# A change to a kernel

A Trainium2 kernel in raw Bass. Each change is traced through the code before it is run; then its result is given, and at the end why.

## The inputs

From the reference program:

~~~python
D_MODEL = 1024
BATCH = 1
SEQ = 512
DEPTH = 1
DEC_BATCH = 1
DEC_SEQ = 32
PAST_LEN = 256
CHUNK = 64
Q_BLOCK = 128
HEAD_DIM = 64
N_HEADS_A = 8
N_HEADS_B = 8
WIDTH_A = N_HEADS_A * HEAD_DIM
WIDTH_B = N_HEADS_B * HEAD_DIM
IDX_HEADS = 8
IDX_DIM = 64
TOPK_MAX = 256
ROPE_THETA = 500000.0
EPS = 1e-6
NEG_INF = -1e30
D_IN = 4 * WIDTH_A + IDX_HEADS * IDX_DIM + IDX_DIM + IDX_HEADS + 4 * WIDTH_B + 2 * D_MODEL
kernel_name = "dsa_stickbreaking_gated_hybrid_step"
_drawn_inputs = setup_inputs
def setup_inputs(seed: int = 0) -> dict:
    key = jax.random.key(seed)
    ks = jax.random.split(key, 16)
    nrm = lambda k, shape, scale: jax.random.normal(k, shape, jnp.float32) * scale
    return {
        "x_prompt": nrm(ks[0], (BATCH, SEQ, D_MODEL), 1.0),
        "x_sample": nrm(ks[1], (DEC_BATCH, DEC_SEQ, D_MODEL), 1.0),
        "cache_a_k": nrm(ks[2], (DEPTH, DEC_BATCH, PAST_LEN, N_HEADS_A, HEAD_DIM), 1.0),
        "cache_a_v": nrm(ks[3], (DEPTH, DEC_BATCH, PAST_LEN, N_HEADS_A, HEAD_DIM), 1.0),
        "cache_idx_k": nrm(ks[4], (DEPTH, DEC_BATCH, PAST_LEN, IDX_DIM), 1.0),
        "cache_b_k": nrm(ks[5], (DEPTH, DEC_BATCH, PAST_LEN, N_HEADS_B, HEAD_DIM), 1.0),
        "cache_b_v": nrm(ks[6], (DEPTH, DEC_BATCH, PAST_LEN, N_HEADS_B, HEAD_DIM), 1.0),
        "norm_g": 1.0 + nrm(ks[7], (DEPTH, D_MODEL), 0.02),
        "w_in": nrm(ks[8], (DEPTH, D_MODEL, D_IN), D_MODEL ** -0.5),
        "q_norm_g": 1.0 + nrm(ks[9], (DEPTH, HEAD_DIM), 0.02),
        "k_norm_g": 1.0 + nrm(ks[10], (DEPTH, HEAD_DIM), 0.02),
        "idx_k_norm_g": 1.0 + nrm(ks[11], (DEPTH, IDX_DIM), 0.02),
        "w_a_out": nrm(ks[12], (DEPTH, WIDTH_A, D_MODEL), WIDTH_A ** -0.5),
        "w_b_out": nrm(ks[13], (DEPTH, WIDTH_B, D_MODEL), WIDTH_B ** -0.5),
        "w_o": nrm(ks[14], (DEPTH, D_MODEL, D_MODEL), D_MODEL ** -0.5),
    }
def setup_inputs(seed=0):
    import zlib
    import numpy as np
    out = dict(_drawn_inputs(seed))
    spreads = {}
    factors = {'cache_b_k': 3.033, 'norm_g': 2.844, 'q_norm_g': 8.0, 'idx_k_norm_g': 2.759}
    for name, (base, spread) in spreads.items():
        noise = np.random.default_rng([zlib.crc32(name.encode()), seed]).standard_normal(out[name].shape)
        drawn = base * np.exp(spread * noise) if base else spread * noise
        out[name] = __import__('jax').numpy.asarray(drawn.astype(out[name].dtype))
    for name, factor in factors.items():
        out[name] = (out[name] * factor).astype(out[name].dtype)
    return out
~~~

## The kernel

This version passes the check below. Parts that the changes do not touch are left out, as marked.

~~~python
from contextlib import ExitStack
import numpy as np
import concourse.bass as bass
from concourse import mybir
F32 = mybir.dt.float32
F32R = mybir.dt.float32r
BF16 = mybir.dt.bfloat16
ALU = mybir.AluOpType
ACT = mybir.ActivationFunctionType
AX = mybir.AxisListType
P = 128
D = 1024
KC = D // P
SEQ, DEC, PAST = 512, 32, 256
NT = SEQ + DEC
HALF_NT = NT // 2
H, HD = 8, 64
PAIRS = H // 2
W = H * HD
EC = W // P
CHUNK = 64
TOPK_P = min(256, SEQ // 4)
TOPK_S = min(256, (PAST + DEC) // 4)
SKEYS = PAST + DEC
KEYS = SEQ + SKEYS
EPS = 1e-6
NEG = -1e30
TAKEN = -3e38
ROT = HD // 4
HR = ROT // 2
UC = 256
TILES = [(0, P), (P, P), (2 * P, P), (3 * P, P), (SEQ, DEC)]
QA, KA, VA, UA, QI = (W * i for i in range(5))
KI = QI + W
WI = KI + HD
QB = WI + H
KB, VB, UB = QB + W, QB + 2 * W, QB + 3 * W
GA = QB + 4 * W
GB = GA + D
KW = HD + H
FIRST = KW + W
FIRST_AT = NT + 1
CHUNK_COLS = FIRST_AT + FIRST
QOFF = {3: 0, 2: 512, 0: 896, 1: 1024}
PACK = 1280
KIND = {"vb": "tm", "ka": "tm", "qa": "tm", "va": "tm", "kb": "fm", "qb": "fm", "ub": "fm", "ua": "fm"}
COL = {"vb": VB, "kb": KB, "qb": QB, "ka": KA, "qa": QA, "va": VA, "ua": UA, "ub": UB}
# ... lines 48 to 58 stand in the diff
U = {name: i for i, (name, _) in enumerate(UNITS)}
GROUPS = []
FIRST_GROUP, LAST_GROUP = {}, {}
for _u in range(GROUPED):
    FIRST_GROUP[_u] = len(GROUPS)
    if UNITS[_u][1] == "tm":
        GROUPS += [(_u, t) for t in ((0, 1, 2, 3) if UNITS[_u][0][2] == "1" else (4, 0, 1, 2, 3) if _u else (0, 1, 4, 2, 3))]
    else:
        GROUPS += [(_u, (f, h)) for f in range(UC // P) for h in range(2)]
    LAST_GROUP[_u] = len(GROUPS) - 1
def sample_group(u):
    first = u - int(UNITS[u][0][2])
    return FIRST_GROUP[first] + (2 if first == 0 else 0)
def tile_group(name, t):
    if t == 4:
        return sample_group(U[name])
    return FIRST_GROUP[U[name]] + t + (1 if name[2] == "0" and U[name] else 0)
def groups_of(*names):
    return [g for n in names for g in range(FIRST_GROUP[U[n]], LAST_GROUP[U[n]] + 1)]
STEPS = [(p, blocks) for p in range(PAIRS) for blocks in ((3,), (2,), (1, 0))]
N_STEPS = len(STEPS) + 1
BLOCK_COL = {3: 0, 2: 0, 1: 0, 0: 256}
DOT_FILL = groups_of("vb1")[3:] + groups_of("ka0")
DOTS_PER_FILL = 4
# ... lines 83 to 90 stand in the diff
Q_SQUARE, Q_ROTATE = 16, 22
def b_fill(t):
# ... lines 93 to 99 stand in the diff
    return t % 3 == 2 or t == len(STEPS)
def step_blocks(t):
    return STEPS[t][1] if t < len(STEPS) else ("s",)
def step_width(t):
    return SKEYS if t == len(STEPS) else sum(P * (i + 1) for i in step_blocks(t))
def turned_cols(t):
    return 128 * (step_blocks(t)[0] + 1) if step_blocks(t)[0] != 1 else 384
def turned_at(blocks, i, j):
    return P * j if len(blocks) == 1 else {(0, 0): 0, (1, 0): P, (1, 1): 2 * P}[(i, j)]
BANK = []
for _g in range(len(GROUPS)):
    if _g in DOT_FILL:
        BANK.append((6, 7, 4, 5)[DOT_FILL.index(_g) % 4])
    elif _g in PRE_B:
        BANK.append((6, 7, 2, 3)[PRE_B.index(_g) % 4])
    elif _g in B_FILL:
        BANK.append((7, 2, 3)[B_FILL.index(_g) % 3])
# ... lines 117 to 124 stand in the diff
def outs_by(act, g):
    return sum(1 for k in range(g + 1) if ON_ACT[k] == act)
def bank_before(g):
    for p in range(g - 1, -1, -1):
        if BANK[p] == BANK[g]:
            return p
    return None
def unit_cols(u):
    return 2 * EC * P if UNITS[u][1] == "mix" else KC * UC
def raw_count(u):
    return 16 * (u // 2 + 1)
def direct_index(u):
    return sum(kind not in ("fast", "out", "last") for _, kind in UNITS[:u])
def fast_index(u):
    return sum(kind == "fast" for _, kind in UNITS[:u])
def big_index(u):
    return sum(kind != "mix" for _, kind in UNITS[:u])
ITEMS = ([("iq", p) for p in range(PAIRS)] + [("ik", 0), ("is", 0)]
         + [("ak", p) for p in range(PAIRS)] + [("ks", 0)]
         + [("aq", p) for p in range(PAIRS)] + [("qs", 0)])
I_ITEMS = range(0, 6)
K_ITEMS = range(6, 11)
Q_ITEMS = range(11, 16)
ITEM_BANK = [n % 6 for n in range(len(ITEMS))]
SCORED = [3, 2, 1, "s"]
SUM_FIRST = 6
DOTS = [(h, b) for b in SCORED[:3] for h in range(H)] + [(0, "s"), (4, "s")]
DOT_BANKS = 4
ROUNDS = {3: TOPK_P // 8, 2: TOPK_P // 8, 1: TOPK_P // 8, "s": TOPK_S // 8}
MIX_BANK = [4, 0, 4, 0, 4, 0, 4, 0]
OUT_BANK = [4, 5, 6, 7]
FORMS = {"b11": 0, "t1": 1, "t3": 2, "t2": 3, "t4": 4, "b22": 5, "b21": 6}
QUAD = {"b11": 0, "b12": 1, "b22": 2, "b21": 3}
# ... lines 158 to 160 left out
PRODUCTS = [("p1", "b11", "x11", "a"), ("p5", "t1", "s1", "b"), ("p6", "t2", "s2", "a"), ("p3", "b22", "s4", "b"),
            ("p7", "t3", "s3", "a"), ("p2", "b21", "x12", "c"), ("p4", "t4", "x22", "a")]
AT = {n: k + 1 for k, (n, _, _, _) in enumerate(PRODUCTS)}
SUM_STEPS = (1, 3, 5)
OUTS = D // UC
K_HALVES = ((0, 1, 4, 5), (2, 3, 6, 7))
M_FORMS = ("s1", "s2", "s4", "s3")
# ... lines 168 to 182 left out
def summed_at(pair, form):
    return len(M_FORMS) * pair + M_FORMS.index(form) + 1
# ... lines 185 to 187 left out
def build(nc, x_kw_qi, cache_a_k, cache_a_v, cache_idx_k, cache_b_k, cache_b_v, q_norm_g, k_norm_g,
# ... lines 189 to 191 left out
    with ExitStack() as ctx:
# ... lines 193 to 217 left out
        tm = by(5, sb("tm", 5 * D)[:, :])
# ... lines 219 to 289 left out
        for k, n in enumerate(("s1", "s2", "s4")):
            s_hi[n] = by(KC // 2, sb_at(f"{n}_hi", half_x, F32R, at_tm + 8 * k * half_x)[:, :])
            s_lo[n] = by(KC // 2, sb_at(f"{n}_lo", half_x, F32R, at_tm + 8 * k * half_x + 4 * half_x)[:, :])
        s_sum = {n: by(KC // 2, v) for n, v in (("s1", wk_flat[:, 4096:4096 + half_x]),
                                                ("s2", wk_flat[:, 4096 + half_x:4096 + 2 * half_x]),
                                                ("s4", q_flat[:, PAIRS * NT:PAIRS * NT + half_x]),
                                                ("s3", q_flat[:, PAIRS * NT + half_x:PAIRS * NT + 2 * half_x]))}
        assert at_tm + 24 * half_x <= at_wk
        for n, c, h in (("x11", 0, 0), ("x12", 4, 0), ("s3", 0, 1), ("x22", 4, 1)):
# ... lines 299 to 306 left out
        s_raw = {n: by(KC // 2, sb_at(f"m{n}_sum", half_x, F32, at_tm + 8 * k * half_x + 4 * half_x)[:, :])
                 for k, n in ((1, "s2"), (2, "s4"))}
# ... lines 309 to 352 left out
        def wview(buf, uu):
            return by(2 * EC if UNITS[uu][1] == "mix" else KC, half_of(buf, uu))
        def half_of(buf, uu):
            n, kind, d = unit_cols(uu), UNITS[uu][1], UNITS[uu][0][3:]
# ... lines 357 to 361 left out
        def m_block(part, block_, k):
            if block_ in ("s1", "s3"):
                return ((s1_hi, s1_lo) if block_ == "s1" else (s3_hi, s3_lo))[part][k]
            if block_ in ("s2", "s4"):
# ... lines 366 to 368 left out
        def m_sum(form, k):
            if form in ("s1", "s3"):
                return (s1_sum if form == "s1" else s3_raw)[k]
# ... lines 372 to 389 left out
        def group_out_wait(eng, g):
            eng.wait_ge(group_act if ON_ACT[g] else group_dve, outs_by(ON_ACT[g], g))
        def gates_counted(d, f):
            return 2 * (d - EARLY_GATES) + f + 1
        block = ctx.enter_context(nc.Block())
        @block.sync
        def _(sp):
            def load_unit(name):
                uu = U[name]
                if uu >= 2 and UNITS[uu - 2][1] == "fast":
                    sp.wait_ge(f_lo_done, len(PARTS) * (fast_index(uu - 2) + 1))
                elif uu >= 2:
                    sp.wait_ge(w_lo, direct_index(uu - 2) + 1)
                    if UNITS[uu - 2][1] == "tm":
                        sp.wait_ge(group_done, sample_group(uu - 2) + 1)
                src = w_mixes[int(name[3:])] if UNITS[uu][1] == "mix" else w_units[big_index(uu)]
                sp.dma_start(half_of(raw, uu), src).then_inc(raw_ready[uu % 2], 16)
            def load_out(o):
                uu = U[f"out{o}"]
                if o == 0:
                    sp.wait_ge(f_lo_done, len(PARTS) * len(FAST))
# ... lines 411 to 444 left out
            group_out_wait(sp, LAST_GROUP[U["vb1"]])
# ... lines 446 to 453 left out
            group_out_wait(sp, LAST_GROUP[U["kb1"]])
# ... lines 455 to 460 left out
            for name in ("ua0", "ua1", "va0", "va1"):
# ... lines 462 to 465 left out
            load_unit("gate0")
            sp.wait_ge(pv_done, N_STEPS)
            sp.dma_start(vals[:, 4:6, :], rows_p(cache_a_v)).then_inc(cache_av_in, 16)
            load_unit("gate1")
            group_out_wait(sp, LAST_GROUP[U["va1"]])
# ... lines 471 to 475 left out
            for name, _ in UNITS[U["gate2"]:U["mix2"]]:
                load_unit(name)
            load_out(0)
            for name, _ in UNITS[U["mix2"]:U["mix6"]]:
# ... lines 480 to 499 left out
        def _(pe):
# ... lines 501 to 576 left out
            def group(g):
                uu, part = GROUPS[g]
                if UNITS[uu][1] == "tm" and part == 4:
                    for u in (uu, uu + 1):
                        pe.wait_ge(raw_ready[u % 2], raw_count(u))
                elif g == (tile_group(UNITS[uu][0], 0) if UNITS[uu][1] == "tm" else FIRST_GROUP[uu]):
# ... lines 583 to 585 left out
                if bank_before(g) is not None:
                    group_out_wait(pe, bank_before(g))
                bank = ps[:, BANK[g], :]
                if UNITS[uu][1] == "tm" and part == 4:
# ... lines 590 to 599 left out
                for c in range(KC):
                    if g == 0:
                        pe.wait_ge(xn_lo, c + 1)
                    for a, b in PASSES:
                        w = wview(wpart[b], uu)[:, c, :]
                        if UNITS[uu][1] == "tm":
# ... lines 606 to 613 left out
            def unit(name):
                for g in groups_of(name):
# ... lines 616 to 621 left out
            for g in groups_of("vb0"):
# ... lines 623 to 642 left out
            for g in groups_of("vb1")[:3]:
# ... lines 644 to 657 left out
            def z(t):
# ... lines 659 to 663 left out
                if t < len(STEPS) and t % 3 == 0:
                    group_out_wait(pe, FIRST_GROUP[U[f"qb{t // 6}"]] + 2 * (t // 3 % 2) + 1)
# ... lines 666 to 730 left out
            for t in range(N_STEPS + 2):
# ... lines 732 to 734 left out
                if t >= 2:
                    if t == 2:
                        group_out_wait(pe, max(g for g in range(B_FILL[0]) if BANK[g] == 6))
                        pe.wait_ge(cache_bv_in, 16)
                        group_out_wait(pe, LAST_GROUP[U["vb1"]])
# ... lines 740 to 747 left out
            group(POST_B[0])
# ... lines 749 to 751 left out
            for bank in (2, 3):
                group_out_wait(pe, max(g for g in B_FILL if BANK[g] == bank))
# ... lines 754 to 756 left out
            group(POST_B[1])
# ... lines 758 to 760 left out
            for g in POST_B[2:]:
# ... lines 762 to 779 left out
                                                 skip_group_check=True)
                else:
                    for p in range(PAIRS):
                        for r in range(2):
                            last = pe.matmul(ps[DEC * p:DEC * p + DEC, bank + r, 0:SKEYS], qP[HD * r:HD * r + HD, p, SEQ:NT],
                                             kT[HD * r:HD * r + HD, p, SEQ:KEYS], start=True, stop=True,
                                             skip_group_check=True)
                last.then_inc(lg_done, 1)
            def gate(d, f, halves=(0, 1)):
                uu = U[f"gate{d}"]
                if f == 0:
                    pe.wait_ge(w_lo, direct_index(uu) + 1)
                for h in halves:
                    k = 0
                    for c in range(KC):
                        for a, b in PASSES:
                            mm = pe.matmul(ps[:, 2 * f + h, 0:HALF_NT], wview(wpart[b], uu)[:, c, P * f:P * f + P],
                                           xpart[a][:, c, halved(h)], start=(k == 0), stop=(k == 23))
                            k += 1
                if halves[-1] == 1:
                    mm.then_inc(gates_done, 1)
            def weigh_a(t):
                if t == 0:
                    group_out_wait(pe, LAST_GROUP[U["va0"]])
                    group_out_wait(pe, A_FILL[1])
                if t == 2 * 3:
                    group_out_wait(pe, LAST_GROUP[U["va1"]])
                if t == len(STEPS):
                    pe.wait_ge(cache_av_in, 16)
                    group_out_wait(pe, LAST_GROUP[U["va1"]])
                if t >= 3 and t % 3 == 0:
                    pe.wait_ge(av_out, t // 3)
                weigh_pair(t, probT, pt_out, av_done)
# ... lines 813 to 820 stand in the diff
                        turn(2 * d - 2 + k, prob, p_done, pt_out, pt_done)
                    if k == 1 and d >= 1:
                        pe.wait_ge(mx_done, 2 * d + 1)
                    if k == 1 and d >= 1 and ends_pair(2 * d - 2):
# ... lines 825 to 831 stand in the diff
                        weigh_a(t)
            gate(EARLY_GATES, 0, (1,))
            turn(N_STEPS - 1, prob, p_done, pt_out, pt_done)
            gate(EARLY_GATES, 1, (0,))
            weigh_a(N_STEPS - 1)
            gate(EARLY_GATES, 1, (1,))
            def weights_of(i, form, part):
                o = QUARTER * FORMS[form]
                return by(KC // 2, (slots_hi, slots_lo)[part][i % 2][:, o:o + QUARTER])
            def fast_gate(i):
                banks = FAST_BANKS[i % 2]
                for n, form, block_, b in PRODUCTS:
                    part = [form in p for p in PARTS].index(True)
                    pe.wait_ge(f_lo_done, len(PARTS) * i + part + 1)
                    if n == "p1":
                        if i >= 2:
                            pe.wait_ge(f_act, 4 * (i - 2) + 4)
                        else:
                            pe.wait_ge(gates_sig, 1)
                    elif n == "p5":
                        if i == 0:
                            pe.wait_ge(s_low, 3)
                        if i >= 2:
                            pe.wait_ge(f_dve, 3 * (i - 2) + 1)
                        else:
                            pe.wait_ge(gates_sig, 2)
                    elif n == "p6":
                        pe.wait_ge(f_act, 4 * i + 1)
                    elif n == "p3":
                        pe.wait_ge(f_act, 4 * i + 2)
                    elif n == "p7":
                        pe.wait_ge(f_act, 4 * i + 3)
                        if i == 0:
# ... lines 865 to 879 left out
            for i in range(len(FAST)):
# ... lines 881 to 884 left out
            def mix(d):
                uu = U[f"mix{d}"]
                pe.wait_ge(w_lo, direct_index(uu) + 1)
                if d == 0:
                    pe.wait_ge(f_dve, 3 * len(FAST))
                elif d == 1:
                    pe.wait_ge(f_act, 4 * len(FAST))
# ... lines 892 to 905 left out
            for d in range(D // P):
# ... lines 907 to 914 left out
            pe.wait_ge(mix_used, D // P - 1)
            pe.wait_ge(m_lo, D // P - 1)
# ... lines 917 to 919 left out
            pe.wait_ge(m_lo, D // P)
# ... lines 921 to 923 left out
            def out(o):
                banks = OUT_BANKS[o % 2]
                for n, form, block_, b in PRODUCTS:
                    part = [form in p for p in PARTS].index(True)
                    pe.wait_ge(y_lo_done, len(PARTS) * (o - 1) + (0, 2, 3, 1)[part] + 1)
                    if n == "p1":
                        if o >= 2:
                            pe.wait_ge(y_added, taken_by(o - 1, -1))
                        else:
                            pe.wait_ge(mix_used, D // P)
# ... lines 934 to 957 left out
        def _(act):
# ... lines 959 to 963 left out
            def w_high(name):
                uu = U[name]
                act.wait_ge(raw_ready[uu % 2], raw_count(uu))
                if uu >= 2:
                    v = uu - 2
                    kind, d = UNITS[v][1], UNITS[v][0][3:]
                    if v < GROUPED:
                        act.wait_ge(group_done, LAST_GROUP[v] + 1)
                    elif kind == "fast":
                        act.wait_ge(f_done, len(PRODUCTS) * (len(FAST) - 1))
# ... lines 974 to 1037 left out
            def evacuate(g):
                uu, part = GROUPS[g]
                name = UNITS[uu][0]
                act.wait_ge(group_done, g + 1)
                bank = ps[:, BANK[g], :]
                if UNITS[uu][1] == "fm":
                    f, h = part
                    dst = (kT if name[0] == "k" else qP)[:, 2 * int(name[2]) + f, halved(h)]
                    act.activation(dst, bank[:, 0:HALF_NT], ACT.Copy,
                                   scale=1.0 if name[0] == "k" else HD ** -0.5).then_inc(group_act, 1)
                    return
                t, n = part, TILES[part][1]
                c, wide = UC * int(name[2]), W if part == 4 else UC
                if name[0] == "v":
                    dst = vals[0:n, t if t < 4 else 6, c:c + wide]
                else:
                    c += W if name[:2] == "ka" else 0
                    dst = tm[0:n, t, c:c + wide]
                if g == FIRST_GROUP[U["va0"]]:
                    act.wait_ge(st_vb, 32)
                if g == FIRST_GROUP[U["ka0"]]:
                    act.wait_ge(st_ki, 32)
                if t == 4:
                    for q in range(4):
                        ins = act.activation(dst[:, P * q:P * (q + 1)], bank[DEC * q:DEC * q + DEC, 0:P], ACT.Copy)
                else:
                    ins = act.activation(dst, bank[0:n, 0:UC], ACT.Copy)
                ins.then_inc(group_act, 1)
            def sigmoid_u(g):
                k = U_GROUPS.index(g)
                act.wait_ge(group_done, g + 1)
                if k >= 1:
                    group_out_wait(act, U_GROUPS[k - 1])
                act.activation(silu_tmp, ps[:, BANK[g], 0:HALF_NT], ACT.Sigmoid).then_inc(u_sig, 1)
            def unit_next(g):
                if g == LAST_GROUP[GROUPS[g][0]]:
                    w_high(UNITS[GROUPS[g][0] + 2][0])
            def filled(g):
                if ON_ACT[g]:
                    evacuate(g)
                elif UNITS[GROUPS[g][0]][0][0] == "u":
                    sigmoid_u(g)
                unit_next(g)
            for g in groups_of("vb0"):
                evacuate(g)
            for n in I_ITEMS:
# ... lines 1084 to 1097 left out
                if n == 2:
                    filled(groups_of("vb1")[0])
            act.wait_ge(cache_i_in, 16)
            act.activation(ikT[:, 0, SEQ:SEQ + PAST], past_i, ACT.Copy).then_inc(item_hi, 1)
            for g in groups_of("vb1")[1:3]:
# ... lines 1103 to 1112 left out
            def square_tile(t, c, k, name):
                n = TILES[t][1]
                group_out_wait(act, tile_group(name, t))
# ... lines 1116 to 1157 left out
                    square_tile(slot - Q_SQUARE, 0, 5 + slot - Q_SQUARE, "qa1")
            for t in range(N_STEPS + 2):
                mine = b_fill(t)
                if t < N_STEPS:
                    sigmoids(t)
                if t + 1 < N_STEPS:
                    begin_z(t + 1)
                filled(mine[0])
                query_squares(2 * t)
                if 1 <= t <= N_STEPS:
                    turned(t - 1, aT, at_done, pv_done, at_out)
                for g in mine[1:]:
                    filled(g)
                query_squares(2 * t + 1)
            def item(n):
                kind, p = ITEMS[n]
                act.wait_ge(item_done, n + 1)
                bank = ps[:, ITEM_BANK[n], :]
                if n == K_ITEMS.start:
                    act.wait_ge(st_kb, 16)
                if kind == "aq":
                    ins = act.activation(qP[:, p, 0:SEQ], bank, ACT.Copy)
                elif kind == "ak":
                    ins = act.activation(kT[:, p, 0:SEQ], bank, ACT.Copy)
                elif kind == "qs":
                    ins = act.activation(qP[:, :, SEQ:NT], by(PAIRS, bank[:, 0:PAIRS * DEC]), ACT.Copy)
                else:
                    ins = act.activation(kT[:, :, SEQ + PAST:KEYS], by(PAIRS, bank[:, 0:PAIRS * DEC]), ACT.Copy)
                ins.then_inc(item_out, 1)
            filled(POST_B[0])
            for n in K_ITEMS:
                item(n)
            filled(POST_B[1])
# ... lines 1191 to 1199 stand in the diff
                    act.wait_ge(p_done, t - 1)
                k = 4 * (t % 2)
                for r in range(2):
                    for i in step_blocks(t):
                        o, n = (0, SKEYS) if i == "s" else (BLOCK_COL[i], n_keys(i))
                        pr = prob[:, t % 2, r, o:o + n]
                        last = act.activation(pr, pr, ACT.Exp, bias=nmx[:, k:k + 1], accum_out=esum[:, k:k + 1])
                        k += 1
                last.then_inc(e_done, 1)
            def high_b(c):
                if c == 0:
                    act.wait_ge(s3_low, 1)
                act.wait_ge(pv_out, 5)
                act.activation(ohi_b[:, c, :], oT[:, PAIRS + c, :], ACT.Copy).then_inc(o_hi, 1)
            def high_a(c):
                if c == 0:
                    act.wait_ge(f_done, len(PRODUCTS) * (len(FAST) - 1) + AT["p7"])
                act.wait_ge(av_out, PAIRS + 1)
                act.activation(ohi_a[:, c, :], oT[:, c, :], ACT.Copy).then_inc(o_hi, 1)
            def sum_high(k):
                if k == 0:
                    act.wait_ge(item_done, len(ITEMS))
                    group_out_wait(act, U_GROUPS[-1])
                act.wait_ge(s_summed, k + 1)
                n = ("s1", "s2", "s4")[k]
                act.activation(s_hi[n], s_sum[n], ACT.Copy).then_inc(s_high, 1)
            act.wait_ge(st_ka, 32)
            def filled_a(d, k):
                for g in a_fill(d)[k:k + 1]:
                    if ON_ACT[g]:
                        evacuate(g)
            for d in range(TWOS):
                now, ago = steps_of(d), steps_of(d - 1)
# ... lines 1233 to 1235 left out
                if d == TWOS - 1:
# ... lines 1237 to 1243 left out
                for g in a_fill(d):
                    if g != A_FILL[-1]:
                        unit_next(g)
                if d in SUM_STEPS:
                    sum_high(SUM_STEPS.index(d))
            def fast_high(i, part):
                uu = U[FAST[i]]
                if part == 0:
# ... lines 1252 to 1254 left out
                    elif i == 1:
                        act.wait_ge(gates_done, gates_counted(EARLY_GATES, 1))
# ... lines 1257 to 1271 left out
            act.wait_ge(gates_done, gates_counted(EARLY_GATES, 0))
            act.activation(by(2, gates[EARLY_GATES][:, 0, :]), ps[:, 0:2, 0:HALF_NT], ACT.Sigmoid).then_inc(gates_sig, 1)
            for part in range(1, len(PARTS)):
                fast_high(0, part)
            act.wait_ge(gates_done, gates_counted(EARLY_GATES, 1))
            act.activation(by(2, gates[EARLY_GATES][:, 1, :]), ps[:, 2:4, 0:HALF_NT], ACT.Sigmoid).then_inc(gates_sig, 1)
            act.wait_ge(s3_moved, 1)
            act.activation(s_hi["s3"], s3_sum, ACT.Copy).then_inc(s3_high, 1)
            def taken(i, product, f, h):
                act.wait_ge(f_done, len(PRODUCTS) * i + AT[product])
                bank = ps[:, FAST_BANKS[i % 2]["b" if product == "p5" else "a"], 0:HALF_NT]
                act.activation(gates[EARLY_GATES + 1 + i][:, f, halved(h)], bank, ACT.Copy).then_inc(f_act, 1)
            def next_high(i, part):
                if i + 1 < len(FAST):
# ... lines 1286 to 1288 left out
            for i in range(len(FAST)):
# ... lines 1290 to 1298 left out
                if i == len(FAST) - 1:
# ... lines 1300 to 1302 left out
                if i < EARLY_GATES:
                    group_out_wait(act, LAST_GROUP[U[f"gate{i}"]])
# ... lines 1305 to 1307 left out
                g = gates[EARLY_GATES + 1 + i]
                act.activation(g, g, ACT.Sigmoid).then_inc(f_sig, 1)
            def out_high(o, part):
# ... lines 1311 to 1313 left out
                if part == 0:
                    act.wait_ge(out_raw[o], 16)
                    if o == 1:
                        act.wait_ge(f_done, len(PRODUCTS) * len(FAST))
# ... lines 1318 to 1329 left out
            for d in range(D // P):
                if d + 2 < D // P:
# ... lines 1332 to 1352 left out
        def _(dve):
# ... lines 1354 to 1398 left out
            dve.tensor_scalar(xss[:, 0:5], ps[:, 5, 0:10:2], 1.0 / D, EPS, ALU.mult, ALU.add).then_inc(x_mean, 1)
# ... lines 1400 to 1468 left out
            def evacuate(g):
                uu, (f, h) = GROUPS[g]
                name = UNITS[uu][0]
                bank = ps[:, BANK[g], 0:HALF_NT]
                if name[0] == "g":
                    dve.wait_ge(group_done, g + 1)
                    ins = dve.tensor_copy(gates[int(name[4:])][:, f, halved(h)], bank)
                else:
                    dve.wait_ge(u_sig, U_GROUPS.index(g) + 1)
                    su = suA if name[1] == "a" else suB
                    ins = dve.tensor_tensor(su[:, 2 * int(name[2]) + f, halved(h)], bank, silu_tmp, ALU.mult)
                ins.then_inc(group_dve, 1)
            def filled(g):
                if not ON_ACT[g]:
                    evacuate(g)
            def unit_next(g):
                if g is not None and g == LAST_GROUP[GROUPS[g][0]]:
                    w_low(UNITS[GROUPS[g][0] + 2][0])
# ... lines 1487 to 1491 left out
            def topk(*blocks):
                live = [b for b in blocks if rounds_done[b] < ROUNDS[b]]
                for what in ("max", "take"):
                    for b in live:
# ... lines 1496 to 1498 left out
                        t8 = top[0:m, SCORED.index(b), :]
# ... lines 1500 to 1518 left out
            def fill(g):
                filled(g)
                if filling[0] is not None:
                    unit_next(filling[0])
                filling[0] = g
            for g in groups_of("vb1")[:3]:
# ... lines 1525 to 1609 left out
            def weighed(n, done, out, c0, su):
                dve.wait_ge(done, 3 * n + 3 if n < PAIRS else N_STEPS)
                group_out_wait(dve, U_GROUPS[(0 if c0 else 2 * PAIRS) + (2 * n + 2 if n < PAIRS else 2 * PAIRS) - 1])
# ... lines 1613 to 1637 left out
                    weighed((t - 4) // 3, pv_done, pv_out, PAIRS, suB)
                if t < N_STEPS:
                    scan(t)
                for k in range(2):
                    for g in mine[k:k + 1]:
                        fill(g)
                    if rounds_done != ROUNDS:
                        topk_half()
                        if rounds_done == ROUNDS:
                            topk_end()
                    query_norms(2 * t + k)
            weighed(PAIRS, pv_done, pv_out, PAIRS, suB)
            def x_part(n, part):
                c, h = {"11": (0, 0), "12": (4, 0), "21": (0, 1), "22": (4, 1)}[n]
                return (xhi, xlo)[part][:, c:c + KC // 2, halved(h)].bitcast(F32)
            def sum_x(out, a, b, op):
                link(dve.tensor_tensor(out, a, b, op))
            def x_sums_of(n):
                v = s_sum[n]
                if n == "s1":
                    sum_x(v, x_part("21", 0), x_part("22", 0), ALU.add)
                    sum_x(v, v, x_part("21", 1), ALU.add)
                    sum_x(v, v, x_part("22", 1), ALU.add)
                elif n == "s2":
                    sum_x(v, s_sum["s1"], x_part("11", 0), ALU.subtract)
                    sum_x(v, v, x_part("11", 1), ALU.subtract)
                elif n == "s4":
                    sum_x(v, x_part("12", 0), s_sum["s2"], ALU.subtract)
                    sum_x(v, v, x_part("12", 1), ALU.add)
                else:
                    sum_x(v, x_part("11", 0), x_part("21", 0), ALU.subtract)
                    sum_x(v, v, x_part("11", 1), ALU.add)
                    sum_x(v, v, x_part("21", 1), ALU.subtract)
# ... lines 1671 to 1677 stand in the diff
                dve.tensor_tensor(s_lo[n], s_sum[n], s_hi[n].bitcast(F32), ALU.subtract).then_inc(s_low, 1)
            def masked(t):
                dve.wait_ge(lg_done, t + 1)
                if t >= 2:
                    dve.wait_ge(pt_done, t - 1)
                if t == len(STEPS):
                    dve.wait_ge(bias_rep, 64)
                bank, k = 2 * (t % 2), 4 * (t % 2)
                for r in range(2):
                    for i in step_blocks(t):
                        if i == "s":
                            o, n, mask = 0, SKEYS, bias_r
                        else:
                            o, n, mask = BLOCK_COL[i], n_keys(i), bias[:, QOFF[i]:QOFF[i] + n_keys(i)]
                        last = dve.tensor_tensor_reduce(prob[:, t % 2, r, o:o + n], ps[:, bank + r, o:o + n], mask, 1.0, -3e38,
                                                        ALU.add, ALU.max, mx[:, k:k + 1])
                        k += 1
                link(last)
                k0 = 4 * (t % 2)
                dve.tensor_scalar(nmx[:, k0:k], mx[:, k0:k], -1.0, None, ALU.mult).then_inc(mx_done, 1)
            def normed(t):
                dve.wait_ge(e_done, t + 1)
                blocks = step_blocks(t)
                k = 4 * (t % 2)
                link(dve.reciprocal(rsum[:, k:k + 2 * len(blocks)], esum[:, k:k + 2 * len(blocks)]))
                for r in range(2):
                    for i in blocks:
                        o, n = (0, SKEYS) if i == "s" else (BLOCK_COL[i], n_keys(i))
                        pr = prob[:, t % 2, r, o:o + n]
                        last = dve.tensor_scalar(pr, pr, rsum[:, k:k + 1], None, ALU.mult)
                        k += 1
                last.then_inc(p_done, 1)
            def o_low(c):
                dve.wait_ge(o_hi, c + 1)
                n, hi = (PAIRS + c, ohi_b[:, c, :]) if c < PAIRS else (c - PAIRS, ohi_a[:, c - PAIRS, :])
                dve.tensor_tensor(olo[:, n, :], oT[:, n, :], hi.bitcast(F32), ALU.subtract).then_inc(o_lo, 1)
            def third_moved():
                dve.wait_ge(mx_done, N_STEPS)
                dve.tensor_copy(s3_sum, s_sum["s3"]).then_inc(s3_moved, 1)
            def first_sums():
                uu = U[FAST[0]]
                dve.wait_ge(raw_ready[uu % 2], raw_count(uu))
                dve.wait_ge(lg_done, N_STEPS)
                dve.wait_ge(s3_moved, 1)
                q = [raw[:, uu % 2, QUARTER * k:QUARTER * (k + 1)] for k in range(4)]
                t = {n: slots_t[0][:, QUARTER * FORMS[n]:QUARTER * (FORMS[n] + 1)] for n in ("t1", "t2", "t4")}
                both = slots_t[0][:, QUARTER * FORMS["t1"]:QUARTER * (FORMS["t1"] + 2)]
                dve.tensor_tensor(both, raw[:, uu % 2, QUARTER:3 * QUARTER], raw[:, uu % 2, 0:2 * QUARTER],
                                  ALU.subtract).then_inc(t_done, 1)
                dve.wait_ge(t_done, 1)
                dve.tensor_tensor(t["t2"], q[QUAD["b22"]], t["t1"], ALU.subtract).then_inc(t_done, 1)
                dve.wait_ge(t_done, 2)
                dve.tensor_tensor(t["t4"], q[QUAD["b21"]], t["t2"], ALU.subtract).then_inc(t_done, 1)
            for d in range(TWOS):
                now, fill_d = steps_of(d), a_fill(d)
                if d >= 2 and ends_pair(2 * d - 3):
                    weighed((2 * d - 3) // 3, av_done, av_out, 0, suA)
                masked(now[0])
                if d == TWOS - 1:
# ... lines 1737 to 1743 stand in the diff
                if len(now) == 2:
                    masked(now[1])
                if d >= 1 and ends_pair(2 * d - 2):
                    weighed((2 * d - 2) // 3, av_done, av_out, 0, suA)
                for g in fill_d[1:2]:
                    filled(g)
                if len(now) == 2:
                    normed(now[1])
                if d in SUM_STEPS:
                    sum_low(SUM_STEPS.index(d))
            weighed(PAIRS - 1, av_done, av_out, 0, suA)
            def fast_low(i, part):
                dve.wait_ge(f_hi_done, len(PARTS) * i + part + 1)
                if part == 1:
                    dve.wait_ge(t_done, 3 * i + 2)
                uu, first = U[FAST[i]], PARTS[part][0]
                o, n = QUARTER * FORMS[first], QUARTER * len(PARTS[part])
                lo, hi = slots_lo[i % 2][:, o:o + n], slots_hi[i % 2][:, o:o + n].bitcast(F32)
                if first in QUAD:
                    src = raw[:, uu % 2, QUARTER * QUAD[first]:QUARTER * QUAD[first] + n]
                else:
                    src = slots_t[i % 2][:, o:o + n]
                dve.tensor_tensor(lo, src, hi, ALU.subtract).then_inc(f_lo_done, 1)
            fast_low(0, 0)
            first_sums()
            weighed(PAIRS, av_done, av_out, 0, suA)
            for part in range(1, len(PARTS)):
                fast_low(0, part)
            dve.wait_ge(s3_high, 1)
            dve.tensor_tensor(s_lo["s3"], s3_sum, s_hi["s3"].bitcast(F32), ALU.subtract).then_inc(s3_low, 1)
            def added(i, product, copied, f, h):
                dve.wait_ge(f_act, 4 * i + copied)
                dve.wait_ge(f_done, len(PRODUCTS) * i + AT[product])
                bank = ps[:, FAST_BANKS[i % 2][{"p3": "b", "p7": "a", "p2": "c"}[product]], 0:HALF_NT]
                v = gates[EARLY_GATES + 1 + i][:, f, halved(h)]
                dve.tensor_tensor(v, v, bank, ALU.add).then_inc(f_dve, 1)
            def next_low(i, part):
                if i + 1 < len(FAST):
                    fast_low(i + 1, part)
                elif part in (1, 3):
                    w_low(f"mix{part // 2}")
            def weight_sums(i):
                uu = U[FAST[i]]
                dve.wait_ge(raw_ready[uu % 2], raw_count(uu))
                if i >= 2:
                    dve.wait_ge(f_done, len(PRODUCTS) * (i - 1))
                else:
                    dve.wait_ge(gates_done, gates_counted(EARLY_GATES, 1))
                q = [raw[:, uu % 2, QUARTER * k:QUARTER * (k + 1)] for k in range(4)]
                t = {n: slots_t[i % 2][:, QUARTER * FORMS[n]:QUARTER * (FORMS[n] + 1)]
                     for n in ("t1", "t2", "t3", "t4")}
                both = slots_t[i % 2][:, QUARTER * FORMS["t1"]:QUARTER * (FORMS["t1"] + 2)]
                dve.tensor_tensor(both, raw[:, uu % 2, QUARTER:3 * QUARTER], raw[:, uu % 2, 0:2 * QUARTER],
                                   ALU.subtract).then_inc(t_done, 1)
                dve.wait_ge(t_done, 3 * i + 1)
                dve.tensor_tensor(t["t2"], q[QUAD["b22"]], t["t1"], ALU.subtract).then_inc(t_done, 1)
                dve.wait_ge(t_done, 3 * i + 2)
                dve.tensor_tensor(t["t4"], q[QUAD["b21"]], t["t2"], ALU.subtract).then_inc(t_done, 1)
            for i in range(len(FAST)):
                if i + 1 < len(FAST):
                    weight_sums(i + 1)
                next_low(i, 0)
                next_low(i, 1)
                added(i, "p3", 3, 1, 0)
                next_low(i, 2)
                added(i, "p7", 2, 1, 1)
                if i >= 1:
                    o_low(i - 1)
                next_low(i, 3)
                added(i, "p2", 1, 0, 0)
            for c in range(PAIRS, 2 * PAIRS):
                o_low(c)
            def sums_m(k, forms):
                for form, a, b, op in (("s1", m_raw(0, k, 1), m_raw(1, k, 1), ALU.add),
                                       ("s2", m_sum("s1", k), m_raw(0, k, 0), ALU.subtract),
                                       ("s4", m_raw(1, k, 0), m_sum("s2", k), ALU.subtract),
                                       ("s3", m_raw(0, k, 0), m_raw(0, k, 1), ALU.subtract)):
                    if form not in forms:
                        continue
                    if form in ("s2", "s4"):
                        dve.wait_ge(ms_summed, summed_at(k, form) - 1)
                    elif form == "s1":
                        dve.wait_ge(mixed, K_HALVES[1][k] + 1)
                    else:
                        dve.wait_ge(m_lo, K_HALVES[1][k] + 1)
                    dve.tensor_tensor(m_sum(form, k), a, b, op).then_inc(ms_summed, 1)
            def sums_low(these):
                for k, form in these:
                    dve.wait_ge(ms_high, M_AT[(k, form)])
                    dve.tensor_tensor(m_block(1, form, k), m_sum(form, k), m_block(0, form, k).bitcast(F32),
                                      ALU.subtract).then_inc(ms_low, 1)
            def out_sums(o, step):
                if o >= OUTS:
                    return
                slot, w = OUT_SLOT[o], half_of(raw, U[f"out{o}"])
                t = {n: slots_t[slot][:, QUARTER * FORMS[n]:QUARTER * (FORMS[n] + 1)] for n in ("t1", "t2", "t4")}
                q = {n: w[:, QUARTER * QUAD[n]:QUARTER * (QUAD[n] + 1)] for n in ("b22", "b21")}
                if step == 0:
                    dve.wait_ge(out_raw[o], 16)
                    if o == 1:
                        dve.wait_ge(f_done, len(PRODUCTS) * len(FAST))
                    else:
                        dve.wait_ge(y_done, product_at(o - 1, 0))
# ... lines 1847 to 1885 left out
            for d in range(D // P):
                if d <= EARLY_GATES:
                    dve.wait_ge(gates_sig, 2 * (EARLY_GATES + 1))
                else:
                    dve.wait_ge(f_sig, d - EARLY_GATES)
# ... lines 1891 to 1897 left out
                if d in K_HALVES[1]:
                    sums_m(K_HALVES[1].index(d), ("s1", "s2", "s4"))
                if d + 2 < D // P:
# ... lines 1901 to 1903 left out
                if d in K_HALVES[1]:
                    sums_m(K_HALVES[1].index(d), ("s3",))
# ... lines 1906 to 2019 left out
def laid_out(inputs):
    w_in, w_a, w_b, w_o = (np.asarray(inputs[n])[0] for n in ("w_in", "w_a_out", "w_b_out", "w_o"))
    tokens = np.concatenate([np.asarray(inputs["x_prompt"])[0], np.asarray(inputs["x_sample"])[0]], axis=0)
    gains = np.asarray(inputs["norm_g"]).reshape(D, 1)
    first = np.concatenate([gains, tokens.T, w_in[:, KI:KI + KW], w_in[:, QI:QI + W]], axis=1)
    units = []
    for name, kind in UNITS:
        if kind in ("tm", "fm"):
            c = COL[name[:2]] + UC * int(name[2])
            units.append(by_partition(w_in[:, c:c + UC]))
        elif kind == "fast":
            c = P * int(name[4:])
            a, b = (by_partition(w_in[:, k + c:k + c + P]) for k in (GA, GB))
            units.append(np.concatenate([a[:, 0:4], b[:, 0:4], b[:, 4:8], a[:, 4:8]], axis=1).reshape(P, KC, UC))
        elif kind == "gate":
            c = P * int(name[4:])
            units.append(by_partition(np.concatenate([w_in[:, GA + c:GA + c + P], w_in[:, GB + c:GB + c + P]], axis=1)))
        elif kind == "out":
            c = UC * int(name[3:])
            units.append(by_partition(w_o[:, c:c + UC]))
        elif kind == "last":
# ... lines 2041 to 2043 left out
            units.append(np.concatenate([a[:, low], b[:, low], b[:, high], a[:, high]], axis=1).reshape(P, KC, UC))
# ... lines 2045 to 2048 left out
    mixes = [by_partition(np.concatenate([w[:, P * d:P * d + P] for w in (w_a, w_b)], axis=0)) for d in range(D // P)]
    return {"x_kw_qi": first.reshape(KC, P, CHUNK_COLS), "w_units": np.stack(units).reshape(len(units), P, KC * UC),
            "w_mixes": np.stack(mixes).reshape(D // P, P, 2 * EC * P), "rope_const": rope_tables(),
            "cache_a_k": keys("cache_a_k"), "cache_b_k": keys("cache_b_k"),
            "cache_idx_k": np.concatenate([index_keys, index_keys], axis=0)}
def kernel(**inputs):
# ... lines 2055 to 2059 left out
    for name in _INS:
# ... lines 2061 to 2067 left out
        args.append(nc.dram_tensor(f"in_{name}", a.shape, mybir.dt.from_np(a.dtype), kind="ExternalInput").ap())
    for i, shape in enumerate(_OUTS):
        args.append(nc.dram_tensor(f"out_{i}", shape, F32, kind="ExternalOutput").ap())
# ... lines 2071 to 2073 left out
    y = np.asarray(outs[0]).transpose(1, 0, 2).reshape(D, NT).T
# ... lines 2075 to 2079 left out
~~~

## The check

Each version is built for the chip and then run in the instruction-level simulator with its race detector on. The run must end, and the outputs must be finite and agree with the reference within bounds. A version can fail by a data race, a semaphore race, a deadlock, NaN or inf, wrong values, a read of memory that it has not written, or a refusal by the build. The simulator fills memory that was never written with NaN and refuses most reads of bytes that still belong to an earlier tile.

## Change 1, to the kernel above

~~~diff
--- before.py
+++ after.py
@@ -48,11 +48,10 @@
 UNITS = [(n, KIND[n[:2]]) for n in ("vb0", "vb1", "ka0", "ka1", "kb0", "kb1", "qb0", "qb1", "ub0", "qa0", "qa1", "ub1",
                                     "ua0", "ua1", "va0", "va1")]
 N_PROJ = len(UNITS)
-EARLY_GATES = 2
-UNITS += [(f"gate{d}", "gate") for d in range(EARLY_GATES)]
+EARLY_GATES = 0
 GROUPED = len(UNITS)
-UNITS += [("gate2", "gate")]
-FAST = [f"gate{d}" for d in range(3, D // P)]
+UNITS += [(f"gate{EARLY_GATES}", "gate")]
+FAST = [f"gate{d}" for d in range(EARLY_GATES + 1, D // P)]
 UNITS += [(n, "fast") for n in FAST]
 UNITS += [(f"mix{_d}", "mix") for _d in range(D // P)]
 UNITS += [("out0", "out")] + [(f"out{_o}", "last") for _o in range(1, D // UC)]
@@ -83,8 +82,9 @@
 PRE_B = groups_of("ka1", "kb0", "kb1", "qb0")
 B_SLOTS = 2 * (N_STEPS + 2)
 B_FILL = groups_of("qb1", "ub0", "qa0", "qa1", "ub1", "ua0", "ua1")[:B_SLOTS]
-POST_B = groups_of("va0")[:4]
-A_FILL = groups_of("va0")[4:] + groups_of("va1", "gate0", "gate1")
+POST_B = groups_of("va0")[:3]
+A_FILL = groups_of("va0")[3:] + groups_of("va1")
+A_FILLED = [0, 2, 3, 4, 5, 6, 6, 6]
 U_GROUPS = groups_of("ub0", "ub1", "ua0", "ua1")
 assert DOT_FILL + PRE_B + B_FILL + POST_B + A_FILL == list(range(FIRST_GROUP[U["vb1"]] + 3, len(GROUPS)))
 K_SQUARE, K_SCALE = 4, 11
@@ -93,7 +93,7 @@
     return B_FILL[2 * t:2 * t + 2]
 TWOS = (N_STEPS + 1) // 2
 def a_fill(d):
-    return A_FILL[2 * d:2 * d + 2]
+    return A_FILL[A_FILLED[d]:A_FILLED[d + 1]]
 def steps_of(d):
     return [t for t in (2 * d, 2 * d + 1) if 0 <= t < N_STEPS]
 def ends_pair(t):
@@ -117,8 +117,7 @@
     elif _g in POST_B:
         BANK.append((7, 6)[POST_B.index(_g) % 2])
     elif _g in A_FILL:
-        _k = A_FILL.index(_g)
-        BANK.append(7 if _k % 2 == 0 else 6 if _k == 1 else 1)
+        BANK.append(6 if A_FILL.index(_g) == 1 else 7)
     else:
         BANK.append(6 + _g % 2)
 ON_ACT = [UNITS[u][0][0] in "vkq" for u, _ in GROUPS]
@@ -813,8 +812,6 @@
             for d in range(TWOS):
                 fill = a_fill(d)
                 for t in steps_of(d):
-                    if d >= 2 and t == 2 * d:
-                        group_out_wait(pe, a_fill(d - 1)[1])
                     logits(t)
                 for k in range(2):
                     if d >= 1:
@@ -825,7 +822,7 @@
                         weigh_a(2 * d - 2)
                     if k < len(fill):
                         group(fill[k])
-                    else:
+                    elif k == 1 and d == TWOS - 1:
                         gate(EARLY_GATES, 0, (0,))
                 for t in steps_of(d - 1):
                     if t % 2 or not ends_pair(t):
@@ -1191,9 +1188,8 @@
             for n in Q_ITEMS:
                 item(n)
             link(act.activation(esum[:, 0:2], unity, ACT.Exp))
-            for g in POST_B[2:-1]:
+            for g in POST_B[2:]:
                 filled(g)
-            evacuate(POST_B[-1])
             def exps(t):
                 act.wait_ge(mx_done, t + 1)
                 if t >= 2:
@@ -1671,7 +1667,8 @@
                 dve.sem_inc(s_summed, 1)
             for k, g in enumerate(POST_B):
                 fill(g)
-                x_sums_of(("s1", "s2", "s4", "s3")[k])
+                x_sums_of(("s1", "s2", "s4")[k])
+            x_sums_of("s3")
             def sum_low(k):
                 dve.wait_ge(s_high, k + 1)
                 n = ("s1", "s2", "s4")[k]
@@ -1737,7 +1734,8 @@
                     third_moved()
                 if d >= 1:
                     for g in a_fill(d - 1):
-                        unit_next(g)
+                        if g != A_FILL[-1]:
+                            unit_next(g)
                 normed(now[0])
                 for g in fill_d[0:1]:
                     filled(g)
~~~

### Trace

1. The hunks, in order.
- Units: `EARLY_GATES` 2 → 0. `GROUPED` becomes 16, the direct gate is gate0 (unit 16), `FAST` is gate1..gate7 (7 units, 17..23; before 5 units, 19..23). mix0 stays unit 24.
- Fills: `POST_B` has 3 groups, `A_FILL` is va0[3:] plus va1, and `A_FILLED` is new.
- `a_fill` slices by `A_FILLED`.
- `BANK` of `A_FILL`: 6 for index 1, otherwise 7; bank 1 is dropped.
- PE: the `group_out_wait` before `logits` goes; `gate(EARLY_GATES, 0, (0,))` runs only at `k == 1`, last `d`.
- ACT: every group of `POST_B[2:]` goes through `filled`.
- DVE: three sums inside the `POST_B` loop, s3 after it; `unit_next` is skipped for `A_FILL[-1]`.

2. Group numbers. `N_STEPS` = 13, `TWOS` = 7. va0 is ordered (4,0,1,2,3), call these a0..a4; va1 is (0,1,2,3), b0..b3. `POST_B` = a0,a1,a2 on banks 7,6,7. `A_FILL` = a3,a4,b0,b1,b2,b3 on banks 7,6,7,7,7,7. Fills: d0 a3,a4; d1 b0; d2 b1; d3 b2; d4 b3; d5 and d6 none. `A_FILLED` has 8 entries, enough for `d + 1` = 7. With `d` = -1 the slice would be [6:0], empty. The concatenation assert holds, since `GROUPS` now ends at b3.

3. Bank reuse. Does a bank-7 group overwrite an unevacuated one? `group` has `group_out_wait(pe, bank_before(g))`, so a3 waits on a2, b0 on a3, b1 on b0, and so on. Bank 6: a4 is the group at `A_FILL[1]`, and `weigh_a(0)` waits on `LAST_GROUP[U["va0"]]` and `A_FILL[1]`, both a4 now. That closes bank 6 before `weigh_pair`.

4. The removed PE wait. It guarded bank 1, used by fills of odd index 3 and up, against `logits(2d)` on banks 0 and 1. No fill uses bank 1 any more, so nothing is left to guard. `gate(0, 0, (0,))` at d = 6, k = 1 still follows `pe.wait_ge(mx_done, 2 * d + 1)` = 13, which covers `masked(12)` reading banks 0 and 1.

5. va1 timing. `weigh_a(6)` waits for b3 to be evacuated. `ends_pair` is left out. If `weigh_a(6)` sits at k = 1 of d = 4 or at the end of d = 4, `group(b3)` at k = 0 of d = 4 precedes it on PE. ACT's `filled_a(4, 0)` position is left out; the printed lines show no cycle here.

6. Weight buffers. ACT `unit_next(a4)` at d0 calls `w_high` on unit 14 + 2 = 16, gate0; DVE `w_low` follows at d1. b3 would name unit 17, a fast unit, and both engines skip it with `g != A_FILL[-1]`. `direct_index(16) + 1` = 17, matched by one `w_low` per direct unit. In `w_high`, v = 14 < `GROUPED` waits on `group_done` for a4. Parity is kept: the direct gate is even (18 → 16), `FAST[0]` odd (19 → 17), last fast unit 23.

7. SP loads. The literal `load_unit("gate0")` waits `w_lo` ≥ 15 (va0's `w_low`, issued in the `B_FILL` stage) and, as va0 is "tm", `group_done` ≥ a0 + 1. `load_unit("gate1")` waits `w_lo` ≥ 16 and a0. Both are met early. The loop `UNITS[U["gate2"]:U["mix2"]]` then loads gate2: unit 16 is not fast, so it waits `w_lo` ≥ 17, met at d1. gate3 waits `f_lo_done` ≥ `len(PARTS)`·1. `raw_count` stays `16 * (u // 2 + 1)` with loads still in unit order. Stores between gate1 and gate2 wait on b3, which does not depend on gate2. No deadlock appears.

8. DVE `fill` lag. `fill(g)` runs `unit_next` for the previous group. Before, the last `POST_B` group a3 was left pending and was not a last group; now a2 is left pending and is not one either. a4's `unit_next` comes from the d1 loop. On ACT, `filled(a2)` is `evacuate` plus a no-op `unit_next`. `s_summed` still counts s1, s2, s4, s3 in that order.

9. s3 sum. `x_sums_of("s3")` writes into `q_flat` beyond `PAIRS * NT` and reads xhi/xlo, in the same DVE order as before. `fill(a3)` did nothing on DVE for a v group, so no wait went with it.

10. Gate sigmoids. Before, the early gates got their sigmoid under `if i < EARLY_GATES`, each presumably adding 2 to `gates_sig`. Now that branch never runs. `gates_sig` reaches 2 from gate0's two activations; DVE waits `2 * (EARLY_GATES + 1)` = 2 for d = 0 and `f_sig` ≥ d for d = 1..7, with 7 increments. `gates_counted(0, f)` = f + 1, as before. The counts agree.

11. gates[0] is now written by ACT at the sigmoid after the d loop, and gates[1], gates[2] in `taken`, all later than their former first writes. The former gates[2..7] slots: gates[2] moves later, gates[3..7] move from i = 0..4 to i = 2..6, also later. Whether anything reuses those bytes afterwards lies in lines left out.

12. `o_low` and `o_hi` in the fast loop. DVE runs `if i >= 1: o_low(i - 1)` for every i, then `for c in range(PAIRS, 2 * PAIRS): o_low(c)`. With 5 fast units this gave c = 0..3 then 4..7, exactly eight calls. With 7 units the loop gives c = 0..5, then 4..7 again: ten calls. Does i = 5 stall? `o_low(4)` waits `o_hi` ≥ 5, which needs four `high_b` and `high_a(0)`. `high_a(0)` waits `f_done` ≥ 7·(7 − 1) + `AT["p7"]` = 42 + 5 = 47, that is p7 of fast gate 6.

13. Following it. `o_low(4)` stands in DVE iteration i = 5, after `added(5, "p7")` and before `next_low(5, 3)`, which is `fast_low(6, 3)`. It also precedes `added(5, "p2")` and all of iteration 6. PE reaches p7 of gate 6 through p1, p5, p6, p3, p7 with forms b11, t1, t2, b22, t3, each waiting `f_lo_done` ≥ `len(PARTS)`·6 + part + 1. `PARTS` is left out; `FORMS` order b11 | t1,t3 | t2,t4 | b22,b21 and `part == 1` waiting `t_done` 3i + 2 fix part 1 as starting on t; four parts are used (`next_low` 0..3). If part 3 holds b22, p3 of gate 6 needs `fast_low(6, 3)`, which stands behind `o_low(4)`: a cycle. The passing order supports this: `next_low(i, 3)` comes after `added(i, "p7")`. A second link: the ACT caller of `high_a` is under `if i == len(FAST) - 1` or later, lines left out, and `o_hi` reaches 5 only through `high_a`, unless ACT's left-out loop calls `high_b(i - 1)` for i up to 6. In that case `high_b(4)` would index `ohi_b[:, 4, :]` out of range or inflate `o_hi`; those lines are not printed and the diff does not alter them.

14. Weighing. The printed DVE loop is unguarded against 7 fast units. `o_low(4)` at i = 5 needs `o_hi` = 5, from `high_a(0)`, which needs p7 of gate 6, which follows p3 of gate 6, which needs the b22 low part that DVE issues after `o_low(4)` under the contiguous `FORMS` layout. That stall holds on every schedule. The rival is a build refusal if ACT's unseen loop calls `high_b(4)` out of range, which would come first but rests on unseen lines. The forecast is a deadlock.

Verdict before the run: it deadlocks (chance of passing: 4 in 100).

### Result

The version deadlocked.

~~~text
DeadlockException: Deadlock detected!
simulate(): machine quiescent with 31 timeline(s) still parked — deadlock:
  core 0 I-243: parked on SemWait { wait: SyncWait { sync_type: semaphore, id: 206, ant_name: Some("f_lo_done"), wait_mode: sem_ge_imm, wait_value: Some(28), wait_reg: None }, receive_overhead_ns: 0 }
  core 0 I-3757: parked on SemWait { wait: SyncWait { sync_type: semaphore, id: 208, ant_name: Some("f_act"), wait_mode: sem_ge_imm, wait_value: Some(25), wait_reg: None }, receive_overhead_ns: 29 }
  core 0 I-5470: parked on SemWait { wait: SyncWait { sync_type: semaphore, id: 209, ant_name: Some("f_dve"), wait_mode: sem_ge_imm, wait_value: Some(18), wait_reg: None }, receive_overhead_ns: 4 }
  core 0 I-6695: parked on SemWait { wait: SyncWait { sync_type: semaphore, id: 188, ant_name: Some("o_hi"), wait_mode: sem_ge_imm, wait_value: Some(5), wait_reg: None }, receive_overhead_ns: 7 }
~~~

## Trying a fix

Steps 12 and 13 found it: `o_hi` ≥ 5 is the wait of `o_low(4)` in iteration 5. `f_act` ≥ 25 puts PE at p6 of fast gate 6, one product before the p3 named there. The repair must end the loop's calls at c = 3.

~~~diff
--- before.py
+++ after.py
@@ -1806,5 +1806,5 @@
                 next_low(i, 2)
                 added(i, "p7", 2, 1, 1)
-                if i >= 1:
+                if 1 <= i <= PAIRS:
                     o_low(i - 1)
                 next_low(i, 3)
~~~

With `PAIRS` = 4 the loop calls `o_low` for c = 0..3 at i = 1..4, and the closing loop adds 4..7: eight calls, as with five fast units. `added(5, "p2")` then brings `f_dve` to 18 and iteration 6 can run. The risk lies in unprinted lines: the ACT callers of `high_b` and `high_a`, and storage read after the longer fast stage. The unchanged parity of the last fast unit speaks for a pass. Chance of passing: 84 in 100.

The patched version passed the check.

The run confirms that bounding the `o_low` calls removes the stall and that no second fault shows in the simulator; the patched version was not run on a chip. The patch cures the fault: it drops only the two calls that the closing loop repeats, adds no wait and gives up no part of the change. Moving all eight calls behind the loop would also break the cycle, but would take c = 0..3 out of the fast-gate loop; that version was not run.

## Why change 1 failed

The deciding rule comes from the code: each engine runs its waits in program order, so a wait must not precede, on its own engine, work that its signal depends on. Five fast gates protected the open guard `if i >= 1:`, because i ended at 4 = `PAIRS`. A chip would hang too: the Trainium skill, Debugging Trainium Hangs, names unsatisfiable semaphore waits as a cause.

The trace in hindsight. Step 12 decided it. Step 5 was false in calling `ends_pair` left out: its body `t % 3 == 2 or t == len(STEPS)` is printed. `ends_pair(6)` is false, so `weigh_a(6)` stands at the end of d = 4, after `group(b3)`, and the step's conclusion holds.

Steps 13 and 14 closed the cycle through p3 and b22 on a guess about the left-out `PARTS`. PE stopped earlier, at p6. The parked wait for `f_dve` ≥ 18 is for `added(5, "p2")`, which step 13 placed behind `o_low(4)` without following it. It is likely ACT's wait, in left-out lines, and would keep ACT from raising `f_act` to 25.

The rival refusal through `high_b(4)` did not occur: the version built, and the patched version alters only the DVE guard. Steps 5, 10 and 11 also rested on left-out lines; the patched version shows no fault there in the simulator.

To carry over. When a change lengthens a list that a loop runs over, such as `FAST`, rerun every open-ended guard in that loop (`if i >= 1`) for the new last trips. Check that each semaphore value waited for there is produced by work that does not depend on anything later in the same engine's program.
